# A change to a kernel

A Trainium2 kernel in raw Bass. Each change is traced through the code before it is run; then its result is given, and at the end why.

## The inputs

From the reference program:

~~~python
D_MODEL = 1024
BATCH = 1
SEQ = 256
DEPTH = 2
HEAD_DIM = 64
MIX_WIDTH = D_MODEL
A_HEADS = 4
DIFF_QK_DIM = HEAD_DIM // 2
DIFF_V_DIM = HEAD_DIM
B_HEADS = 6
C_HEADS = 6
DILATED_PATTERNS = ((128, 1), (512, 4), (2048, 16))
Q_BLOCK = 128
ROPE_THETA = 10000.0
D_FF = 2816
CONV_WIDTH = 3
NORM_EPS = 1e-6
SUBLN_EPS = 1e-5
FORGET_BIAS_INIT = 4.0
A_Q = A_HEADS * 2 * DIFF_QK_DIM
A_K = A_HEADS * 2 * DIFF_QK_DIM
A_V = A_HEADS * DIFF_V_DIM
B_W = B_HEADS * HEAD_DIM
C_W = C_HEADS * HEAD_DIM
IN_COLS = A_Q + A_K + A_V + 3 * B_W + 3 * C_W + C_HEADS
GRID_W = 64
EPS = 1e-6
NA_HEADS = 6
NA_WIN_H = 8
NA_WIN_W = 16
A_WIDTH = NA_HEADS * HEAD_DIM
MLA_HEADS = 6
MLA_Q_RANK = 256
MLA_KV_RANK = 128
MLA_NOPE = 64
MLA_ROPE = 32
MLA_QK = MLA_NOPE + MLA_ROPE
MLA_V = 64
B_WIDTH = MLA_HEADS * MLA_V
CONV_GROUPS = 4
CONV_CH = CONV_GROUPS * HEAD_DIM
CONV_W = 3
C_WIDTH = CONV_CH
D_MIX = A_WIDTH + B_WIDTH + C_WIDTH
IN_COLS_2 = sum(IN_SIZES)
N_EXPERTS = 16
EXPERT_FF = 1024
def setup_inputs(seed=0):
    out = dict(first_inputs(seed))
    for name, value in second_inputs(seed + 1).items():
        if name != "x":
            out[name + "_2"] = value
    return out
def setup_inputs(seed=0):
    import zlib
    import numpy as np
    out = dict(_drawn_inputs(seed))
    spreads = {}
    factors = {'g_attn': 3.952,
     'diff_lambda': 3.565,
     'subln_g': 5.825,
     'g_mlp': 3.276,
     'conv_b': 4.23,
     'q_norm_a_2': 3.117,
     'k_norm_a_2': 3.32,
     'cq_norm_2': 3.652,
     'q_norm_b_2': 3.806,
     'k_norm_b_2': 3.653,
     'b_router_2': 8.0}
    for name, (base, spread) in spreads.items():
        noise = np.random.default_rng([zlib.crc32(name.encode()), seed]).standard_normal(out[name].shape)
        drawn = base * np.exp(spread * noise) if base else spread * noise
        out[name] = jnp.asarray(drawn.astype(out[name].dtype))
    for name, factor in factors.items():
        out[name] = (out[name] * factor).astype(out[name].dtype)
    return out
~~~

## The kernel

This version passes the check below. Parts that the changes do not touch are left out, as marked.

~~~python
import math
import numpy as np
import concourse.bass as bass
from concourse import mybir
from contextlib import ExitStack
F32 = mybir.dt.float32
ALU = mybir.AluOpType
ACT = mybir.ActivationFunctionType
AX = mybir.AxisListType
P = 128
T = 256
NC_ = T // P
D = 1024
KD = D // P
# ... lines 15 to 20 left out
FCH = DFF // P
UPT = FCH // 2
# ... lines 23 to 35 left out
SLOTS = 6
TILE = 4096
IN1_ORDER = (0, 1, 2, 3, 4, 5)
LAST_IN = 5
MOD_AT = {3: (4, 5), 4: (6, 7), 5: (8, 9)}
SUM_AT = {2: (4,), 3: (5,), 4: (6, 7), 5: (8, 9)}
FLIPS_AT = {3: (0, 1, 2, 3), 4: (4,), 5: (5, 6)}
MODS = ([(0, i) for i in (0, 2, 1, 3, *range(4, 12))] + [(1, i) for i in range(10)], [(1, 10), (1, 11)])
FAST = 4
HALVED = 3
EARLY = (10, 0)
LAGS = (2, 6)
MOD_BANK = 2
DOWN_BANK = {1: 5, 6: 7, 5: 6, 2: 4, 3: 0, 7: 3, 4: 1}
DOWN_FIRST = (1, 6, 5, 7, 2, 3, 4)
DOWN_NEXT = (1, 2, 6, 5, 7, 3, 4)
DOWN_LAST = (1, 6, 5, 3, 2, 7, 4)
DOWN_SUMS = (0, 1, 2, 3, 5, 4)
DOWN_TAIL = (3, 5, 4)
IN_STEPS = ((1, 0), (2, 0), (1, 1), (2, 1), (6, 0), (7, 0), (5, 0), (3, 0), (4, 0), (6, 1), (7, 1), (5, 1), (3, 1), (4, 1),
            (1, 2), (2, 2), (6, 2), (7, 2), (5, 2), (3, 2), (4, 2))
IN_SUMS = (("t2", 0), ("s1", 0), ("s2", 0), ("t1", 0), ("s3", 0), ("s4", 0), ("t4", 0), ("t3", 1), ("t2", 1), ("t1", 1), ("t4", 1),
           ("t3", 2), ("t2", 2), ("t1", 2), ("t4", 2))
IN_READS = ((2, 0), (6, 0), (7, 0), (2, 1), (5, 0), (3, 0), (4, 0), (6, 1), (7, 1), (5, 1), (3, 1), (4, 1),
            (2, 2), (6, 2), (7, 2), (5, 2), (3, 2), (4, 2))
IN_NEEDS = {1: (), 2: (), 6: ("s2", "t2"), 7: ("s3", "t3"), 5: ("s1", "t1"), 3: ("s4",), 4: ("t4",)}
UP_STEPS = (1, 2, 6, 7, 5, 3, 4)
# ... lines 63 to 68 stand in the diff
def _b1_tiles():
    tiles = MODS_FIRST[:]
    for l in range(DEPTH):
        for i, j in enumerate(IN1_ORDER):
            tiles.append((l, "in", j))
            if l == 0 and i in MOD_AT:
                tiles += [(0, "mod", q) for q in MOD_AT[i]]
        tiles += [(l, "out", j) for j in range(2)]
        late = MODS[l][EARLY[l]:]
        steps = [(l, "up", j) for j in range(UPT)] + [(l, "down", j) for j in range(NDOWN)]
        for n, t in enumerate(steps):
            tiles.append(t)
            if LAGS[l] <= n < len(late) + LAGS[l]:
                tiles.append((late[n - LAGS[l]][0], "mod", late[n - LAGS[l]][1]))
    return tiles
NDOWN = (FCH + 3) // 4
B1_TILES = _b1_tiles()
B1_AT = {t: i for i, t in enumerate(B1_TILES)}
B1_N = len(B1_TILES)
B1_SHIFT = -B1_N % SLOTS
IN2_TILES = ((CQ2, ((1152, 416),)), (0, ((0, 512),)), (512, ((512, 512),)), (1024, ((1024, 128), (1568, 384))),
             (1536, ((1952, 384),)))
IN2_WIDTH = tuple(sum(w for _, w in pieces) for _, pieces in IN2_TILES)
B2_TILES = [("in", i) for i in range(5)] + [("small", 0), ("out", 0), ("out", 1)]
B2_AT = {t: i for i, t in enumerate(B2_TILES)}
B2_HEAD = len(B2_TILES)
G_TILES = 3 * KD
# ... lines 96 to 103 left out
    at = 0
    for name, n in (("E", 384), ("ones", P), ("half", 28), ("lead", 1), ("causal", 384), ("mult", 384), ("tri", T), ("colmask", GRID),
                    ("cosA", 64), ("sinA", 64), ("cosB", 128), ("sinB", 128), ("cosM", 64), ("sinM", 64),
                    ("iota", CAP), ("fold", EXP), ("invN", 6), ("inv64", 24), ("invC", 4), ("inv96", 24), ("invD", 2), ("eps5", 8),
                    ("eps6", 28),
                    ("lam", 4), ("rows64", 2)):
        TAB[name] = (at, n)
        at += n
    return at
NTAB = _tab()
FIRST_TAB = TAB["causal"][0]
C1 = {"g_attn": (0, 8), "g_mlp": (8, 8), "b_mod": (16, 48), "conv_w": (64, 66), "conv_b": (130, 22), "subln": (152, 1)}
NC1 = 153
C2 = {"norm_mix": (0, 8), "norm_ffn": (8, 8), "out_norm": (16, 8), "cq": (24, 2), "ckv": (26, 1), "qn": (27, 1),
      "kn": (28, 1)}
NC2 = 29
NCOLS = 2 * NC1 + 8 + 2 * NC2 + 8
R1 = {"fb": (0, 6), "lam": (6, 128)}
NR1 = 134
R2 = {"qnb": (0, 96), "knb": (96, 96), "router": (192, 16)}
NR2 = 208
NROWS = 2 * NR1 + 2 * NR2
HEADS_AT = {6: 4, 7: 5, 8: 6, 9: 7}
PAIRS1 = [("A", i) for i in range(AH)] + [("B", i) for i in range(BH // 2)] + [("C", i) for i in range(CH // 2)]
NP1 = len(PAIRS1)
FIRST_C = PAIRS1.index(("C", 0))
QK_BLOCK = {"A": (0, 2), "B": (4, 7), "C": (10, 13)}
MAPS2 = NAH + MLH
MIXED = ((0, 384), (HC2, 256), (CQ2, 384))
NEAR = ((0, 0, 0), (1, 1, 128), (2, 2, 256), (6, 3, HC2), (7, 7, HC2 + 128))
# ... lines 134 to 140 stand in the diff
    "b1_diff_sumsq": AH, "b1_diff_rstd": 1, "b1_diff_ready": 1,
    "b1_heads_flipped": 3, "b1_heads_by_dve": 6, "b1_heads_by_act": 7,
    "b1_conv_done": UPT, "b1_up_by_act": (11, 29), "b1_product_ready": UPT,
}
B2_COUNT = {
    "b2_bias_loaded": 16 * 16, "b2_latent_done": 8, "b2_latent_by_act": 4, "b2_latent_by_dve": 4,
    "b2_block_flipped": 5, "b2_block_ready": 5, "b2_x_flipped": 8, "b2_x_by_act": 4, "b2_x_by_dve": 4,
    "b2_out_flipped": 5, "b2_out_by_act": 3, "b2_out_by_dve": 2, "b2_out_done": 6,
    "b2_mix_sumsq": 4, "b2_mix_mean": 2, "b2_mix_rstd": 2,
    "b2_half_in_done": 5, "b2_proj_by_act": 5, "b2_proj_by_dve": 5, "b2_compressed_sumsq": 1,
    "b2_compressed_rstd": 1,
    "b2_key_rope_ready": 1, "b2_head_squared": 2, "b2_head_mean": 2, "b2_head_rstd": 2, "b2_heads_normed": 2,
    "b2_latent_squared": 2, "b2_latent_mean": 2, "b2_latent_rstd": 2, "b2_latent_ready": 1,
    "b2_taps_ready": 1, "b2_shifts_done": 1, "b2_shifts_read": 1,
    "b2_conv_ready": 1, "b2_head_flipped": MLH, "b2_head_ready": MLH,
    "b2_mixed_sumsq": 2, "b2_mixed_rstd": 2,
    "b2_mixed_ready": 1,
    "b2_mixer_added": 4, "b2_ffn_sumsq": 4, "b2_ffn_mean": 2, "b2_ffn_rstd": 2, "b2_ffn_normed": 2,
    "b2_router_done": 2, "b2_router_read": 2,
    "b2_logits_done": 2, "b2_logits_ready": 2, "b2_affinity_exps": 2, "b2_affinity_ready": 2,
    "b2_affinity_flipped": 2, "b2_slots_ready": 1, "b2_slots_flipped": 1, "b2_bias_ready": 1,
}
G_COUNT = {
    "g_dve_step": 5, "g_act_step": 3, "g_chosen": 1, "g_weighted": 1, "g_rows_done": 2, "g_rows_by_dve": 1,
    "g_rows_by_act": 1, "g_weights_flipped": 1, "g_weights_ready": 1, "g_gate_silu": 2, "g_hidden_ready": 2,
    "g_hidden_flipped": 2, "g_hidden_by_dve": 1, "g_hidden_by_act": 1, "g_result_by_act": 1, "g_result_by_dve": 1,
    "g_scatter_done": 4, "g_scatter_added": 4,
# ... lines 168 to 187 left out
    def at(self, name, k):
        if self.turn is None:
            return self.sems[name], k
        per = self.counts[name]
        if name in SHARED_COUNT:
            return self.sems[name], sum(per[:self.turn + self.block]) + k
        return self.sems[name], (sum(per[:self.turn]) if isinstance(per, tuple) else self.turn * per) + k
    def up(self, name=None):
        name = name or self.step
        self.sent[name] = self.sent.get(name, 0) + 1
        self.last = (name, self.sent[name])
        return self.sems[name]
    def own(self):
        return self.at(*self.last)
# ... lines 202 to 207 left out
def two_blocks(nc, a, out):
    ctx = ExitStack()
    with ctx:
        def sb(name, shape):
            return ctx.enter_context(nc.sbuf_tensor(name, shape, F32))
        ring = sb("ring", [P, SLOTS, TILE])
# ... lines 214 to 232 left out
        at = [0]
# ... lines 234 to 344 left out
            seen[b1_slot(t)] += 32 if tile[1] == "up" else 16
# ... lines 346 to 401 left out
        def down_scratch(j):
            if j == NDOWN - 1:
                t1, t2, t4 = qk[:, 6656:7168], spare[:, 1536:2048], spare[:, 2048:2560]
                s1, s2, s4 = spare[:, 2560:2688], spare[:, 2688:2816], wide[:, 5632:5760]
            elif j % 2:
                t1, t2, t4 = hT[:, 0:1024], hT[:, 1024:2048], qk[:, 1024:2048]
                s1, s2, s4 = (qk[:, 5120 + 256 * i:5376 + 256 * i] for i in range(3))
            else:
                t1, t2, t4 = (qk[:, 2048 + 1024 * i:3072 + 1024 * i] for i in range(3))
                s1, s2, s4 = (qk[:, 5888 + 256 * i:6144 + 256 * i] for i in range(3))
                if j == 0:
                    s1, s2, s4 = wide[:, 5632:5888], wide[:, 5888:6144], spare[:, 2560:2816]
            g = down_pairs(j)
            return ([v.rearrange("p (g m) -> p g m", g=g) for v in (t1, t2, t4)],
                    [v.rearrange("p (g t) -> p g t", g=g) for v in (s1, s2, s4)])
# ... lines 417 to 420 left out
            v = hT[:, :].rearrange("p (g e c t) -> p e c g t", g=4, e=2, c=2)
            return [[v[:, e, c, :, :] for e in range(2)] for c in range(2)]
        in_t2 = qk[:, 4096:6144].rearrange("p (g m) -> p g m", g=4)
        in_s1, in_s2, in_s4 = (qk[:, 2560 + N * i:2560 + N * (i + 1)].rearrange("p (g t) -> p g t", g=4) for i in range(3))
        def in_bank(m, r):
            return (2, 0, 3, 1)[IN_STEPS.index((m, r)) % 4]
        def in_done(s, m, r):
            if m == 4:
                return tile_done, b1_used(B1_AT[(1, "in", 2 * r + 1)])
            return s.at("b1_block_done", sum(q != 4 for q, _ in IN_STEPS[:IN_STEPS.index((m, r)) + 1]))
        def up_weights(j):
            v = slot_at(B1_AT[(1, "up", j)]).rearrange("p (g e h f m) -> p e f g h m", g=4, e=2, h=2, f=2)
            return [[v[:, e, f, :, :, :] for e in range(2)] for f in range(2)]
        def up_scratch(j):
            return [qk[:, 2048 * (j % 2) + 1024 * i:2048 * (j % 2) + 1024 * (i + 1)].rearrange("p (g h m) -> p g h m", g=4, h=2)
                    for i in range(2)]
        up_t1, up_t2, up_t4 = (v.rearrange("p (g t) -> p g t", g=4) for v in (qk[:, 5120:5632], sm[:, 2, :], qk[:, 6656:7168]))
        def up_joined(j):
            return (qk[:, 4096:5120] if j % 2 else qk[:, 5632:6656]).rearrange("p (h f t) -> p h f t", h=2, f=2)
        def up_block(s, m, j):
            if m == 4:
                return tile_done, b1_used(B1_AT[(1, "up", j)])
            return s.at("b1_block_done", 18 + 6 * (j - 2) + UP_STEPS.index(m) + 1)
        def up_read(s, m, j):
            if m == 1:
                return s.at("b1_up_by_act", 3 * j - 3)
            return s.at("b1_proj_by_dve", 18 + 6 * (j - 2) + UP_READS.index(m) + 1)
# ... lines 448 to 454 stand in the diff
            return s.at("b1_block_done", (6, 72)[L] + DOWN_LAST.index(m) + 1)
        def r2(l, name):
            o, n = R2[name]
            o += 2 * NR1 + l * NR2
            return rows[:, o:o + n]
        def half1(p, e):
            kind, i = PAIRS1[p]
            qb_, kb_ = QK_BLOCK[kind]
            if kind == "A":
                return dict(q=qb_ + i // 2, k=kb_ + i // 2, at=64 * (i % 2) + 32 * e, n=32, scale=32 ** -0.5, v=B1_V["A"] + HD * i)
            return dict(q=qb_ + i, k=kb_ + i, at=64 * e, n=64, scale=HD ** -0.5, v=B1_V[kind] + HD * (2 * i + e))
        def copied1(s, p, e):
            return s.at(("att_probsT_ready", "b1_probsT_by_dve")[e], p + 1)
        def head_cols(p):
            kind, i = PAIRS1[p]
            return B1_Q[kind] + 2 * HD * i
        def head_block(p):
            kind, i = PAIRS1[p]
            return (2 if kind == "B" else 5) + i
        def map2(m):
            if m < NAH:
                return dict(kind="N", q=qT[:, m // 2, :], k=kN[:, m, :], scale=HD ** -0.5, h=m)
            t = xqk[m % 2]
            return dict(kind="M", q=t[0:MQK, 0:T], k=t[0:MQK, T:2 * T], scale=MQK ** -0.5, h=m - NAH)
        def x_ready(L, c, n):
            if L == 0:
                return sems["b1_mlp_added"], 4 * (DEPTH - 1) + 2 * c + n + 1
# ... lines 482 to 484 left out
        def _(sp):
# ... lines 486 to 499 left out
            half_in(0, slice(0, 4), sems["b1_head_loaded0"])
            half_in(1, slice(0, 4), sems["b1_head_loaded1"])
            sp.wait_ge(tile_done, b1_used(0))
            half_in(2, slice(0, 4), sems["b1_head_loaded2"])
            mod_tile(2)
            mod_tile(3)
            for i in range(HALVED):
                half_in(i, slice(4, 8), arrived[b1_slot(FAST + i)])
# ... lines 508 to 633 left out
        def _(pe):
# ... lines 635 to 682 left out
            for L in range(DEPTH):
                s = Count(sems, L, COUNTS, "dve_step")
                def modulation(q):
# ... lines 686 to 688 left out
                    pe.wait_ge(*s.at("b1_mod_summed", q + 1 - (FAST if L == 0 else 0)))
                    if done or L:
                        pe.wait_ge(*s.at("b1_mod_ready", q))
                    elif q >= 2:
                        pe.wait_ge(*s.at("b1_mod_ready", q - 1))
# ... lines 694 to 700 left out
                def modulation_raw(q):
                    t = q
                    pe.wait_ge(*b1_loaded(t))
                    if q >= 2:
                        pe.wait_ge(*s.at("b1_raw_copied", 2))
# ... lines 706 to 711 left out
                def modulation_col(q):
# ... lines 713 to 716 left out
                    last.then_inc(s.up("b1_mod_col"), 1)
                def bank1(i, c):
                    return (4, 6)[c] if i == 2 else 2 * (i % 2) + c
                def linear1(i, j, c, ks=range(KD)):
# ... lines 721 to 735 left out
                    if c == 0:
                        last.then_inc(s.up("b1_block_done"), 1)
# ... lines 738 to 775 left out
                def gate_sums():
# ... lines 777 to 781 left out
                    last.then_inc(s.up("b1_gate_done"), 1)
                def gate_fold():
                    pe.wait_ge(*s.at("b1_gate_read", 1))
# ... lines 785 to 787 left out
                    last.then_inc(s.up("b1_gate_folded"), 1)
                def score1(p):
# ... lines 790 to 796 left out
                    for c, (o, n) in enumerate(CAUSAL_KEYS):
                        for e in range(2):
                            h = half1(p, e)
                            v = slice(h["at"], h["at"] + h["n"])
# ... lines 801 to 840 left out
                def product1(m, r):
# ... lines 842 to 845 left out
                    for name in IN_NEEDS[m]:
                        key = (name, 0 if name[0] == "s" else r)
                        if key in IN_SUMS:
                            pe.wait_ge(*s.at("b1_summed", IN_SUMS.index(key) + 1))
                    i = IN_STEPS.index((m, r))
                    if i >= 4:
# ... lines 852 to 854 left out
                        else:
                            pe.wait_ge(*s.at("b1_proj_by_dve", IN_READS.index((was, of)) + 1))
# ... lines 857 to 863 left out
                    else:
                        last.then_inc(s.up("b1_block_done"), 1)
                if L == 0:
                    for i, j in enumerate(IN1_ORDER):
                        ks = high if i < HALVED else range(KD)
                        linear1(i, j, 0, ks)
                        if i == LAST_IN:
                            pe.wait_ge(*s.at("b1_mod_ready", 8))
# ... lines 872 to 936 left out
                if L == 0:
                    pe.wait_ge(*s.at("b1_mod_ready", 10))
# ... lines 939 to 992 left out
                def up(j, o, n):
                    wt = slot_at(B1_AT[(L, "up", j)]).rearrange("p (k n) -> p k n", k=KD)
                    for half in (1, 0):
                        for f in range(2):
                            for k in range(KD):
                                w = half * 256 + f * P
                                last = mm(ps[2 * (j % 2) + half][:, f * T + o:f * T + o + n], wt[:, k, w:w + P],
                                          h8[:, k, o:o + n], start=k == 0, stop=k == KD - 1)
                    if o + n == T:
                        last.then_inc(tile_done, 1)
                pe.wait_ge(*b1_loaded(B1_AT[(L, "up", 0)]))
                stream_ready(2 * L + 1, 0)
                pe.wait_ge(*s.at("b1_mix_added", 3))
                up(0, 0, P)
                flip_stream(2 * L + 1, 1)
                pe.wait_ge(*b1_loaded(B1_AT[(L, "up", 1)]))
                pe.wait_ge(*s.at("b1_mix_added", 4))
                up(1, 0, P)
                stream_ready(2 * L + 1, 1)
                up(0, P, P)
                up(1, P, P)
                late = len(MODS[L]) - EARLY[L]
                def up_seven(j):
                    pe.wait_ge(*b1_loaded(B1_AT[(1, "up", j)]))
                    w, h = up_weights(j), in_rows()
                    s1, s2 = up_scratch(j)
                    blocks = {1: (w[0][0], h[0][0]), 2: (w[0][1], h[0][1]), 3: (w[0][1], h[1][1]), 4: (w[1][1], up_t4),
                              5: (s1, up_t1), 6: (s2, up_t2), 7: (w[1][0], h[1][0])}
                    for m in UP_STEPS:
                        if j > 2:
# ... lines 1023 to 1030 stand in the diff
                        for half in range(2):
                            for g in range(4):
                                last = mm(ps[UP_BANK[m]][:, half * P:(half + 1) * P], lhs[:, g, half, :], rhs[:, g, :],
                                          start=g == 0, stop=g == 3)
                        if m == 4:
                            last.then_inc(tile_done, 1)
                        else:
                            last.then_inc(s.up("b1_block_done"), 1)
                for j in range(2, UPT):
                    if j >= UP_WHOLE[L]:
                        up_seven(j)
                    else:
                        pe.wait_ge(*b1_loaded(B1_AT[(L, "up", j)]))
                        pe.wait_ge(*s.at("b1_product_ready", j - 1))
                        up(j, 0, T)
                    if 0 <= j - LAGS[L] < late:
                        modulation(EARLY[L] + j - LAGS[L])
                pe.wait_ge(*s.at("b1_product_ready", UPT - 1))
                def down(m, tiles, begin, end):
                    for j in tiles:
                        if m not in (1, 2):
                            pe.wait_ge(*down_summed(s, L, j))
                        w, r = down_weights(L, j), down_rows(j)
                        (t1, t2, t4), (s1, s2, s4) = down_scratch(j)
                        lhs, rhs = {1: (r[0][0], w[0][0]), 2: (r[0][1], w[1][0]), 3: (s4, w[1][1]), 4: (r[1][1], t4),
                                    5: (s1, t1), 6: (s2, t2), 7: (r[1][0], w[0][1])}[m]
                        for g in range(down_pairs(j)):
# ... lines 1058 to 1061 left out
                pe.wait_ge(*s.at("b1_mod_ready", EARLY[L] + min(late, UPT - 1 - LAGS[L])))
                for j in range(DOWN_TAIL[0]):
                    pe.wait_ge(*b1_loaded(B1_AT[(L, "down", j)]))
                    for m in (DOWN_NEXT if j else DOWN_FIRST):
                        if L and j == 0 and m in (1, 6, 5, 7, 2):
                            pe.wait_ge(*up_read(s, {1: 1, 6: 2, 5: 6, 7: 5, 2: 7}[m], UPT - 1))
                        if j == 0 and m == 2:
                            if L == 0:
                                pe.wait_ge(*s.at("b1_mod_ready", EARLY[L] + UPT - LAGS[L]))
                        if j == 0 and m == 3:
                            pe.wait_ge(*s.at("b1_product_ready", UPT))
                        last = down(m, (j,), j == 0, False)
                    last.then_inc(tile_done, 1)
                    if UPT + j - LAGS[L] < late:
                        modulation(EARLY[L] + UPT + j - LAGS[L])
                for j in DOWN_TAIL:
                    pe.wait_ge(*b1_loaded(B1_AT[(L, "down", j)]))
                for m in DOWN_LAST:
# ... lines 1080 to 1083 left out
                    else:
                        down(m, DOWN_TAIL, False, True).then_inc(s.up("b1_block_done"), 1)
# ... lines 1086 to 1348 left out
        def _(act):
# ... lines 1350 to 1368 left out
            def square(n, c, h):
                v = slice(h * N, (h + 1) * N)
# ... lines 1371 to 1378 left out
            for L in range(DEPTH):
                s = Count(sems, L, COUNTS, "act_step")
                def raw_copy(q):
                    act.wait_ge(tile_done, b1_used(q))
                    if q >= 2:
                        act.wait_ge(*s.at("b1_mod_col", q - 1))
                    av(acc[:, 0, :], ps[RAW_BANK[q]][:, :], ACT.Copy).then_inc(s.up("b1_mod_raw_act"), 1)
                if L == 0:
# ... lines 1387 to 1392 left out
                    av(h8[:, 4:8, 0:P], ps[5][:, :].rearrange("p (k t) -> p k t", k=4), ACT.Copy)\
                        .then_inc(s.up("b1_raw_copied"), 1)
                    act.wait_ge(*s.at("b1_gain_ready", 1))
                    evac_stream(0, 0, 0)
                    raw_copy(2)
                    act.wait_ge(*s.at("b1_gain_ready", 2))
                    act.wait_ge(*s.at("b1_raw_copied", 2))
# ... lines 1400 to 1428 left out
                def gate_copy():
                    act.wait_ge(*s.at("b1_gate_done", 1))
                    av(fsum, ps[5][:, 0:T], ACT.Copy).then_inc(s.up("b1_gate_read"), 1)
# ... lines 1432 to 1441 left out
                if L == 0:
                    for i, j in enumerate(IN1_ORDER):
                        act.wait_ge(*s.at("b1_block_done", i + 1))
# ... lines 1445 to 1502 left out
                act.wait_ge(*s.at("b1_gain_ready", 3 if L == 0 else 0))
# ... lines 1504 to 1506 left out
                def up_copies(j):
                    act.wait_ge(*up_block(s, 1, j))
# ... lines 1509 to 1513 left out
                for j in range(UPT):
                    if UP_WHOLE[L] <= j + 1 < UPT:
# ... lines 1516 to 1520 left out
                if L == DEPTH - 1:
                    act.wait_ge(*s.at("b1_product_ready", UPT))
                    act.wait_ge(sems["gate_bias"], 48)
                    act.dma_start(gfin, a["g_final"].to_broadcast([P, D])).then_inc(sems["gate_bias"], 16)
                if L == 0:
                    act.wait_ge(*s.at("b1_gain_ready", 5))
# ... lines 1527 to 1732 left out
        def _(pool):
            gp = nc.gpsimd
            def inv_root(s, n, inv, eps, name, src=ss, dst=rs, tmp=tmp28):
                gt = nc.gpsimd.tensor_tensor
                gt(tmp[:, 0:n], src[:, 0:n], tb(inv)[:, 0:n], ALU.mult).then_inc(s.up(), 1)
                pool.wait_ge(*s.own())
                gt(tmp[:, 0:n], tmp[:, 0:n], tb(eps)[:, 0:n], ALU.add).then_inc(s.up(), 1)
                pool.wait_ge(*s.own())
                gt(dst[:, 0:n], tmp[:, 0:n], tb("half")[:, 0:n], ALU.pow).then_inc(s.up(name), 1)
            gp.memset(rpad[:, :], 0.0).then_inc(sems["pads_cleared"], 1)
            gp.memset(fgate[:, DEPTH * KD * CH:DEPTH * KD * CH + 32 - CH], 0.0).then_inc(sems["pads_cleared"], 1)
            gp.memset(router[:, DEPTH * KD * EXP:(DEPTH * KD + 1) * EXP], 0.0).then_inc(sems["pads_cleared"], 1)
            pool.wait_ge(sems["first_tab_loaded"], 16)
            stream = Count(sems, None, COUNTS, "b1_rstd")
            def root_stream(n):
                for c in range(2):
                    pool.wait_ge(*stream.at("b1_square_mean", 2 * n + c + 1))
                    gp.tensor_tensor(rsn[:, c:c + 1], sst[:, c:c + 1], tb("half")[:, 0:1], ALU.pow)\
                        .then_inc(stream.up("b1_rstd"), 1)
            root_stream(0)
            for L in range(DEPTH):
                s = Count(sems, L, COUNTS, "pool_step")
                pool.wait_ge(*s.at("b1_diff_sumsq", AH))
                inv_root(s, 8, "inv64", "eps5", "b1_diff_rstd")
                root_stream(2 * L + 1)
                if L == 0:
                    root_stream(2)
                def up_sums(j):
                    w, (s1, s2) = up_weights(j), up_scratch(j)
# ... lines 1762 to 1782 stand in the diff
                return gp.tensor_tensor(dst, src, tb("half")[:, 0:n], ALU.pow)
            for c in range(2):
                pool.wait_ge(sems["fin_mean"], c + 1)
                root(rsn[:, c:c + 1], sst[:, c:c + 1], 1).then_inc(sems["fin_rstd"], 1)
            for L in range(DEPTH):
                s = Count(sems, L, COUNTS, "pool_step", DEPTH)
                for c in range(2):
                    pool.wait_ge(*s.at("b2_mix_mean", c + 1))
                    if L:
                        root(rmix[:, c:c + 1], smq[:, c:c + 1], 1).then_inc(s.up("b2_mix_rstd"), 1)
                    else:
                        root(rsq[:, c:c + 1], smq[:, c:c + 1], 1).then_inc(s.up(), 1)
                        pool.wait_ge(*s.own())
                        gp.tensor_tensor(rmix[:, c:c + 1], rsq[:, c:c + 1], rsn[:, c:c + 1], ALU.mult)\
                            .then_inc(s.up("b2_mix_rstd"), 1)
                pool.wait_ge(*s.at("b2_bias_loaded", 16 * 16))
                cm = tb("colmask").unsqueeze(1).to_broadcast([P, 48, GRID])
                nb = gbuf[:, :].rearrange("p (r j) -> p r j", j=GRID)
                gp.tensor_tensor(nb, nb, cm, ALU.add).then_inc(s.up("b2_bias_ready"), 1)
                pool.wait_ge(*s.at("b2_compressed_sumsq", 1))
                inv_root(s, 4, "invC", "eps6", "b2_compressed_rstd", ssc, rsc)
                for c in range(2):
                    pool.wait_ge(*s.at("b2_head_mean", c + 1))
                    root(rs[:, 12 * c:12 * c + 12], ss[:, 12 * c:12 * c + 12], 12).then_inc(s.up("b2_head_rstd"), 1)
                for q in range(2):
                    pool.wait_ge(*s.at("b2_latent_mean", q + 1))
# ... lines 1809 to 1817 left out
                gp.tensor_tensor(u, u, v0, ALU.mult).then_inc(s.up(), 1)
                pool.wait_ge(*s.own())
                gp.tensor_tensor(cv2[:, :, :], u, tap(2), ALU.mult).then_inc(s.up(), 1)
                gp.tensor_tensor(v0, u, tap(0), ALU.mult).then_inc(s.up(), 1)
                pool.wait_ge(*s.own())
                gp.tensor_tensor(u, u, tap(1), ALU.mult).then_inc(s.up("b2_taps_ready"), 1)
# ... lines 1824 to 1831 left out
        def _(dve):
# ... lines 1833 to 1838 left out
            def rope(s, v, c, g, hw, cos, sin, t1, t2):
# ... lines 1840 to 1845 left out
                tt(v[:, :, 0, :], t1[:, :, 0, :], t2[:, :, 0, :], ALU.subtract).then_inc(s.up(), 1)
# ... lines 1847 to 1889 left out
            for L in range(DEPTH):
                s = Count(sems, L, COUNTS, "dve_step")
                def accumulate(q, ks=range(KD)):
                    l, i = MODS[L][q]
                    t = B1_AT[(l, "mod", i)]
                    dve.wait_ge(*b1_loaded(t))
                    if q >= 2:
                        was, of = MODS[L][q - 2]
                        dve.wait_ge(tile_done, b1_used(B1_AT[(was, "mod", of)]))
                    wt = slot_at(t).rearrange("p (k n) -> p k n", k=KD)
                    if ks[0] == 0:
                        ts(acc[:, q % 2, :], wt[:, 0, :], csil[:, 0:1], None, ALU.mult).then_inc(s.up(), 1)
                    for k in ks[ks[0] == 0:]:
                        dve.wait_ge(*s.own())
                        stt(acc[:, q % 2, :], wt[:, k, :], csil[:, k:k + 1], acc[:, q % 2, :], ALU.mult, ALU.add)\
                            .then_inc(s.up("b1_mod_summed" if k == KD - 1 else None), 1)
                def mod_out(q):
# ... lines 1907 to 1909 left out
                    if L == 0 and q < FAST:
                        b = COL_BANK[q]
                        dve.wait_ge(*s.at("b1_mod_col", q + 1))
                    else:
                        dve.wait_ge(tile_done, b1_used(t))
                    if i // 2 in (2, 5):
                        n = i - 4 if i < 6 else i - 8
                        dve.wait_ge(sems["gate_bias"], 16 if l == 0 else 32 if i < 6 else 48)
                        tt(gates[:, n, :], ps[b][:, :], gates[:, n, :], ALU.add).then_inc(s.up("b1_mod_ready"), 1)
                    else:
                        tt(modc[:, 4 * i:4 * i + 4], ps[b][:, 0:4], cc1(l, "b_mod", 4 * i, 4), ALU.add)\
                            .then_inc(s.up("b1_mod_ready"), 1)
                def ab(l, which, g):
                    dve.wait_ge(*s.own())
                    o = 8 + 24 * which
                    stt(acol[:, 8 * which:8 * which + 8], modc[:, o:o + 8], 1.0, cc1(l, g, 0, 8), ALU.add, ALU.mult)\
                        .then_inc(s.up("b1_gain_ready"), 1)
                    dve.wait_ge(*s.own())
                def raw_copy(q):
                    dve.wait_ge(tile_done, b1_used(q))
                    if q >= 2:
                        dve.wait_ge(*s.at("b1_mod_col", q - 1))
                    cp(acc[:, 1, :], ps[RAW_BANK[q]][:, :]).then_inc(s.up("b1_mod_raw_dve"), 1)
                def half_gain(o):
                    dve.wait_ge(*s.own())
                    stt(acol[:, o:o + 4], modc[:, 8 + o:12 + o], 1.0, cc1(0, "g_attn", o, 4), ALU.add, ALU.mult)\
                        .then_inc(s.up("b1_gain_ready"), 1)
                    dve.wait_ge(*s.own())
                if L == 0:
                    dve.wait_ge(*stream.at("b1_stream_flipped", 4))
                    cp(h8[:, 4:8, P:T], ps[7][:, :].rearrange("p (k t) -> p k t", k=4)).then_inc(s.up("b1_raw_copied"), 1)
# ... lines 1941 to 1951 left out
                    dve.wait_ge(*s.at("b1_raw_copied", 2))
# ... lines 1953 to 1967 left out
                def lam():
                    dve.wait_ge(*s.at("b1_lambda_exps", 1))
                    tt(lamv[:, 0:1], lamv[:, 3:4], lamv[:, 2:3], ALU.subtract).then_inc(s.up(), 1)
# ... lines 1971 to 2030 left out
                def forget_gate():
                    dve.wait_ge(*s.at("b1_gate_folded", 1))
# ... lines 2033 to 2042 left out
                def rows_sum(name):
                    h = in_rows()
                    if name == "s1":
                        dve.wait_ge(*stream.at("b1_stream_by_act", 24))
                        dve.wait_ge(*stream.at("b1_stream_by_dve", 24))
                    elif name == "s3":
                        dve.wait_ge(*s.at("b1_gate_done", 1))
                    else:
                        dve.wait_ge(*s.own())
                    out_, p, q, op = {"s1": (in_s1, h[1][0], h[1][1], ALU.add), "s2": (in_s2, in_s1, h[0][0], ALU.subtract),
                                      "s3": (h[1][0], h[0][0], h[1][0], ALU.subtract),
                                      "s4": (in_s4, h[0][1], in_s2, ALU.subtract)}[name]
                    tt(out_, p, q, op).then_inc(s.up("b1_summed"), 1)
                def weights_sum(name, r):
                    w = in_weights(r)
                    if name == "t1":
                        dve.wait_ge(*in_done(s, 1, r))
                        tt(w[0][0], w[1][1], in_t2, ALU.subtract).then_inc(s.up("b1_summed"), 1)
                    elif name == "t2":
# ... lines 2062 to 2064 left out
                        else:
                            dve.wait_ge(*s.at("b1_summed", 0))
                        tt(in_t2, w[0][1], w[0][0], ALU.add).then_inc(s.up("b1_summed"), 1)
                    elif name == "t3":
                        for n in range(2):
                            dve.wait_ge(*b1_loaded(B1_AT[(1, "in", 2 * r + n)]))
                        tt(w[0][1], w[1][1], w[0][1], ALU.subtract).then_inc(s.up("b1_summed"), 1)
                    else:
                        dve.wait_ge(*in_done(s, 2, r))
                        tt(w[1][0], in_t2, w[1][0], ALU.subtract).then_inc(s.up("b1_summed"), 1)
                def joined(m, r):
                    a_, b_ = slice(2 * r * N, (2 * r + 1) * N), slice((2 * r + 1) * N, (2 * r + 2) * N)
# ... lines 2077 to 2085 left out
                    out_, p, op = {2: (a0, a0, ALU.add), 6: (b0, b0, ALU.add), 7: (a1, b0, ALU.add), 5: (b0, b0, ALU.add),
                                   3: (b0, b0, ALU.add), 4: (a1, a1, ALU.subtract)}[m]
# ... lines 2088 to 2091 left out
                if L == 0:
                    for i, j in enumerate(IN1_ORDER):
                        for q in SUM_AT.get(i, ()):
                            accumulate(q)
# ... lines 2096 to 2116 left out
                else:
                    weights_sum("t2", 0)
                    evac_stream(2, 1, 0)
                    rows_sum("s1")
                    rows_sum("s2")
# ... lines 2122 to 2194 left out
                def conv(j):
                    dve.wait_ge(tile_done, b1_used(B1_AT[(L, "up", j)]))
                    if j >= 2:
                        dve.wait_ge(*silu_done(s, L, j - 2))
                    y = sm[:, j % 2, :].rearrange("p (f t) -> p f t", f=2)
                    gp = ps[2 * (j % 2) + 1][:, :].rearrange("p (f t) -> p f t", f=2)
                    if j >= UP_WHOLE[L]:
                        gp = up_joined(j)[:, 1, :, :]
                    dve.wait_ge(*s.own())
                    for f in range(2):
                        ts(y[:, f, :], gp[:, f, :], cc1(L, "conv_w", 2 * FCH + 2 * j + f), cc1(L, "conv_b", 2 * j + f),
                           ALU.mult, ALU.add).then_inc(s.up(), 1)
                    for tap_, sh in ((1, 1), (0, 2)):
                        dve.wait_ge(*s.own())
                        for f in range(2):
                            stt(y[:, f, sh:T], gp[:, f, 0:T - sh], cc1(L, "conv_w", tap_ * FCH + 2 * j + f),
                                y[:, f, sh:T], ALU.mult, ALU.add)\
                                .then_inc(s.up("b1_conv_done" if (tap_, f) == (0, 1) else None), 1)
                def product(j):
                    dve.wait_ge(*silu_done(s, L, j))
                    v = up_joined(j)[:, 0, :, :] if j >= UP_WHOLE[L] else ps[2 * (j % 2)][:, :].rearrange("p (f t) -> p f t", f=2)
                    tt(prod[:, 2 * j:2 * j + 2, :], pT[:, j % 2, :].rearrange("p (f t) -> p f t", f=2), v, ALU.mult)\
                        .then_inc(s.up("b1_product_ready"), 1)
                def up_rows_sums():
                    h = in_rows()
                    dve.wait_ge(tile_done, b1_used(B1_AT[(1, "up", 1)]))
                    dve.wait_ge(*stream.at("b1_stream_by_act", 32))
                    tt(h[1][0], h[1][1], h[1][0], ALU.subtract).then_inc(s.up("b1_summed"), 1)
                    dve.wait_ge(*s.own())
                    tt(up_t2, h[1][0], h[0][0], ALU.add).then_inc(s.up("b1_summed"), 1)
# ... lines 2225 to 2230 stand in the diff
                    for m in UP_READS:
                        src = ps[UP_BANK[m]][:, 0:T].rearrange("p (h t) -> p h t", h=2)
                        dve.wait_ge(*up_block(s, m, j))
                        if m == 2:
                            dve.wait_ge(*s.at("b1_up_by_act", 3 * j - 3))
                        else:
                            dve.wait_ge(*s.own())
                        if m == 5:
                            tt(y[1][1], src, y[1][0], ALU.add).then_inc(s.up(), 1)
                        if m == 4:
                            tt(y[1][0], y[1][0], src, ALU.subtract).then_inc(s.up("b1_proj_by_dve"), 1)
                        else:
# ... lines 2243 to 2248 stand in the diff
                    dve.wait_ge(*b1_loaded(B1_AT[(L, "down", j)]))
                    if 2 <= j < NDOWN - 1:
                        dve.wait_ge(tile_done, b1_used(B1_AT[(L, "down", j - 2)]))
                    dve.wait_ge(*s.own())
                    tt(s1, r[1][0], r[1][1], ALU.add).then_inc(s.up(), 1)
                    tt(t1, w[0][1], w[0][0], ALU.subtract).then_inc(s.up(), 1)
                    dve.wait_ge(*s.own())
                    tt(s2, s1, r[0][0], ALU.subtract).then_inc(s.up(), 1)
                    tt(t2, w[1][1], t1, ALU.subtract).then_inc(s.up(), 1)
                    tt(r[1][0], r[0][0], r[1][0], ALU.subtract).then_inc(s.up(), 1)
                    tt(w[0][1], w[1][1], w[0][1], ALU.subtract).then_inc(s.up(), 1)
                    dve.wait_ge(*s.own())
                    tt(s4, r[0][1], s2, ALU.subtract).then_inc(s.up(), 1)
                    tt(t4, t2, w[1][0], ALU.subtract).then_inc(s.up("b1_summed"), 1)
                late = len(MODS[L]) - EARLY[L]
                for j in range(UPT):
                    if j == UPT - 1:
# ... lines 2266 to 2271 stand in the diff
                    product(j)
                    if LAGS[L] <= j < late + LAGS[L]:
                        mod_out(EARLY[L] + j - LAGS[L])
                    if j == UPT - 1:
# ... lines 2276 to 2283 stand in the diff
                down_sums(3)
                if L == 0:
                    accumulate(EARLY[L] + UPT)
                    mod_out(EARLY[L] + UPT + 1 - LAGS[L])
                down_sums(5)
                down_sums(4)
                if L == 0:
                    mod_out(EARLY[L] + UPT + 2 - LAGS[L])
                    ab(1, 0, "g_attn")
                    ab(1, 1, "g_mlp")
                both, more, tmp = sm[:, 0, :], sm[:, 1, :], sm[:, 2, :]
                def gated(src, n):
                    dve.wait_ge(*s.own())
                    tt(tmp, src, gates[:, 2 + n, :], ALU.mult).then_inc(s.up(), 1)
                    dve.wait_ge(*s.own())
                def add(c, n, name=None, op=ALU.add):
                    xv = x[:, c, n * N:(n + 1) * N]
                    tt(xv, xv, tmp, op).then_inc(s.up(name), 1)
                def down_done(m):
                    dve.wait_ge(*down_block(s, L, m))
                    return ps[DOWN_BANK[m]][:, :]
                if L == DEPTH - 1:
                    tt(gmix, c2(0, "norm_mix", 0, 8), cols[:, NCOLS - 8:NCOLS], ALU.mult).then_inc(sems["fin_gain"], 1)
                if L == 0:
                    w = in_weights(0)
                    for n in range(2):
                        dve.wait_ge(*b1_loaded(B1_AT[(1, "in", n)]))
                    tt(w[0][1], w[1][1], w[0][1], ALU.subtract).then_inc(s.up("b1_summed"), 1)
# ... lines 2312 to 2339 left out
                add(1, 1, "b1_mlp_added", ALU.subtract)
# ... lines 2341 to 2684 left out
~~~

## The check

Each version is built for the chip and then run in the instruction-level simulator with its race detector on. The run must end, and the outputs must be finite and agree with the reference within bounds. A version can fail by a data race, a semaphore race, a deadlock, NaN or inf, wrong values, a read of memory that it has not written, or a refusal by the build. The simulator fills memory that was never written with NaN and refuses most reads of bytes that still belong to an earlier tile.

## Change 1, to the kernel above

~~~diff
--- before.py
+++ after.py
@@ -63,6 +63,7 @@
 UP_BANK = {1: 5, 2: 7, 6: 6, 7: 4, 5: 3, 3: 0, 4: 1}
 UP_READS = (2, 6, 7, 5, 3, 4)
 UP_WHOLE = (11, 2)
+UP_PARTS = {3: (0, range(0, 3)), 4: (0, range(3, 6)), 5: (0, range(6, 8)), 6: (1, range(0, 4)), 7: (1, range(4, 8))}
 RAW_BANK = (0, 1, 5, 7)
 COL_BANK = (2, 3, 5, 7)
 MODS_FIRST = [(0, "mod", i) for _, i in MODS[0][:FAST]]
@@ -134,7 +135,7 @@
 FAR = ((3, 4, CQ2), (4, 5, CQ2 + 128), (5, 6, CQ2 + 256))
 B1_COUNT = {
     "b1_out_done": 3, "b1_mix_added": 4, "b1_mlp_added": 4, "b1_mod_raw_act": (2, 0), "b1_mod_raw_dve": (2, 0),
-    "b1_mod_col": (4, 0), "b1_mod_summed": (18, 2), "b1_mod_ready": (22, 2), "b1_gain_ready": (5, 0), "b1_raw_copied": (1, 0), "b1_block_done": (12, 78), "b1_summed": (7, 25), "b1_up_summed": (0, 36), "b1_gate_done": 1, "b1_gate_read": 1, "b1_gate_folded": 1,
+    "b1_mod_col": (4, 0), "b1_mod_summed": (18, 2), "b1_mod_ready": (22, 2), "b1_gain_ready": (5, 0), "b1_raw_copied": (1, 0), "b1_block_done": (12, 78), "b1_summed": (7, 43), "b1_up_summed": (0, 36), "b1_gate_done": 1, "b1_gate_read": 1, "b1_gate_folded": 1,
     "b1_proj_by_act": 6, "b1_proj_by_dve": (6, 72), "b1_rotated": 2, "b1_qk_flipped": 8,
     "b1_qk_ready": 8, "b1_forget_abs": 1, "b1_forget_log": 1, "b1_forget_ready": 1, "b1_cumsum_done": 1,
     "b1_cumsum_ready": 4, "b1_diff_done": AH, "b1_probsT_by_dve": NP1, "b1_lambda_dots": 1, "b1_lambda_exps": 1,
@@ -448,7 +449,7 @@
         def silu_done(s, L, j):
             return s.at("b1_up_by_act", j + 1 if L == 0 else 3 * j + (1 if j < UPT - 1 else -1))
         def down_summed(s, L, j):
-            return s.at("b1_summed", (0, 19)[L] + DOWN_SUMS.index(j) + 1)
+            return s.at("b1_summed", (0, 37)[L] + DOWN_SUMS.index(j) + 1)
         def down_block(s, L, m):
             if m == 4:
                 return tile_done, b1_used(B1_AT[(L, "down", NDOWN - 1)])
@@ -1023,8 +1024,10 @@
                             pe.wait_ge(*up_read(s, m, j - 1))
                         elif m == 5:
                             pe.wait_ge(*s.at("b1_product_ready", 2))
-                        if m in (6, 7, 3):
-                            pe.wait_ge(*s.at("b1_up_summed", 4 * (j - 2) + {6: 2, 7: 3, 3: 4}[m]))
+                        if m in (6, 3):
+                            pe.wait_ge(*s.at("b1_summed", 2 * j + 15 + {6: 1, 3: 2}[m]))
+                        if m in (7, 5):
+                            pe.wait_ge(*s.at("b1_up_summed", 4 * (j - 2) + {7: 4, 5: 2}[m]))
                         if j == 2 and m in (6, 7, 5, 4):
                             pe.wait_ge(*s.at("b1_summed", 15 + {7: 1, 6: 2, 5: 3, 4: 4}[m]))
                         lhs, rhs = blocks[m]
@@ -1762,21 +1765,13 @@
                     pool.wait_ge(*b1_loaded(B1_AT[(1, "up", j)]))
                     if j >= 4:
                         pool.wait_ge(tile_done, b1_used(B1_AT[(1, "up", j - 2)]))
-                    gp.tensor_tensor(s1, w[1][0], w[1][1], ALU.add).then_inc(s.up("b1_up_summed"), 1)
-                    pool.wait_ge(*s.own())
-                    gp.tensor_tensor(s2, s1, w[0][0], ALU.subtract).then_inc(s.up("b1_up_summed"), 1)
-                    gp.tensor_tensor(w[1][0], w[0][0], w[1][0], ALU.subtract).then_inc(s.up("b1_up_summed"), 1)
-                def up_last_sum(j):
-                    w, (s1, s2) = up_weights(j), up_scratch(j)
-                    pool.wait_ge(*up_block(s, 2, j))
-                    pool.wait_ge(*s.own())
-                    gp.tensor_tensor(w[0][1], w[0][1], s2, ALU.subtract).then_inc(s.up("b1_up_summed"), 1)
+                    for g in (slice(0, 2), slice(2, 4)):
+                        gp.tensor_tensor(s1[:, g, :, :], w[1][0][:, g, :, :], w[1][1][:, g, :, :], ALU.add).then_inc(s.up("b1_up_summed"), 1)
+                    for g in (slice(0, 2), slice(2, 4)):
+                        gp.tensor_tensor(w[1][0][:, g, :, :], w[0][0][:, g, :, :], w[1][0][:, g, :, :], ALU.subtract)\
+                            .then_inc(s.up("b1_up_summed"), 1)
                 for j in range(UP_WHOLE[L], UPT):
-                    if j == 2:
-                        up_sums(2)
-                    up_last_sum(j)
-                    if j + 1 < UPT:
-                        up_sums(j + 1)
+                    up_sums(j)
                 s.end()
             stream.end()
             def root(dst, src, n):
@@ -2225,6 +2220,14 @@
                     dve.wait_ge(*s.own())
                     tt(up_t1, h[1][1], up_t2, ALU.subtract).then_inc(s.up("b1_summed"), 1)
                     tt(up_t4, up_t2, h[0][1], ALU.subtract).then_inc(s.up("b1_summed"), 1)
+                def up_second(j):
+                    w, (s1, s2) = up_weights(j), up_scratch(j)
+                    dve.wait_ge(*s.at("b1_up_summed", 4 * (j - 2) + 2))
+                    tt(s2, s1, w[0][0], ALU.subtract).then_inc(s.up("b1_summed"), 1)
+                def up_fourth(j):
+                    w, (s1, s2) = up_weights(j), up_scratch(j)
+                    dve.wait_ge(*s.own())
+                    tt(w[0][1], w[0][1], s2, ALU.subtract).then_inc(s.up("b1_summed"), 1)
                 def up_join(j):
                     v = up_joined(j)
                     y = [[v[:, :, f, c * P:(c + 1) * P] for c in range(2)] for f in range(2)]
@@ -2243,6 +2246,12 @@
                             out_, p = {2: (y[0][0], y[0][0]), 6: (y[0][1], y[0][1]), 7: (y[1][0], y[0][1]),
                                        5: (y[0][1], y[0][1]), 3: (y[0][1], y[0][1])}[m]
                             tt(out_, src, p, ALU.add).then_inc(s.up("b1_proj_by_dve"), 1)
+                        if m == 2:
+                            up_fourth(j)
+                            if j in UP_PARTS:
+                                accumulate(*UP_PARTS[j])
+                        if m == 5 and j + 1 < UPT:
+                            up_second(j + 1)
                 def down_sums(j):
                     w, r = down_weights(L, j), down_rows(j)
                     (t1, t2, t4), (s1, s2, s4) = down_scratch(j)
@@ -2266,6 +2275,7 @@
                         down_sums(0)
                     if L and j == 1:
                         up_rows_sums()
+                        up_second(2)
                     if j >= UP_WHOLE[L]:
                         up_join(j)
                     conv(j)
@@ -2276,8 +2286,6 @@
                         down_sums(1)
                     if L == 0 and j < late:
                         accumulate(EARLY[L] + j)
-                    if L == 1 and 3 <= j < 3 + 2 * late:
-                        accumulate((j - 3) // 2, range(4) if j % 2 else range(4, KD))
                 if L == 0:
                     mod_out(EARLY[L] + UPT - LAGS[L])
                 down_sums(2)
~~~

### Trace

1. The hunks, in order.
- `UP_PARTS` is added: j 3, 4, 5 carry accumulation q=0 with k 0-2, 3-5, 6-7. j 6, 7 carry q=1 with k 0-3, 4-7.
- `b1_summed` for block 1 goes from 25 to 43.
- The base in `down_summed` goes from 19 to 37.
- In `up_seven`, PE blocks 6 and 3 wait on `b1_summed`, and blocks 7 and 5 on `b1_up_summed`.
- Pool now forms only s1 and the new w[1][0], each in two g halves. `up_last_sum` is gone.
- DVE gains `up_second` (s2) and `up_fourth` (w[0][1] in place).
- `up_join` calls `up_fourth(j)` and the part accumulation after m=2, and `up_second(j+1)` after m=5.
- `up_second(2)` follows `up_rows_sums()` at j=1.
- The old end-of-loop accumulation is removed.

2. Pool counts. Each `up_sums(j)` sends four increments of `b1_up_summed`: two for s1, two for w[1][0]. With j=2..10 that is 36, the declared count. At j=2, s1 is complete at 2 and w[1][0] at 4; at j=6, at 18 and 20; at j=10, at 34 and 36. PE waits `4 * (j - 2) + {7: 4, 5: 2}[m]`, which gives those numbers. Block 5 takes s1 and block 7 takes w[1][0], so both waits name the right product.

3. Does Pool overwrite w[1][0] while its own s1 sum still reads it? The wait between them is gone. The same partitions are involved, and the Trainium skill (GPSIMD Engine Reference) says that core k starts instruction N+1 when it finishes its share of N, and core k serves the same 16 partitions in both. Each core therefore reads its w[1][0] before it writes it. How the detector treats this pair is not stated; a small doubt remains.

4. Reuse of s1 and s2. For j>=4 Pool waits `b1_used` of up tile j-2 before it rewrites s1. That tile's last PE block is m=4, after 6 and 5. PE block 6 also waited for `up_second(j-2)`, so the DVE read of the old s1 is finished too. `up_second(j)` waits `b1_up_summed` 4(j-2)+2, so it inherits the same order for s2. DVE's own old read of s2, in `up_fourth(j-2)`, precedes PE block 3 through its wait wherever that wait is right. At j=10 the tile in question is 8, so the check of that wait belongs to step 7.

5. The DVE chain inside `up_join`. `up_fourth(j)` follows the m=2 read, which waited for `up_block(s, 2, j)`, so PE's raw read of w[0][1] is over. s2 came from `up_second(j)` earlier on DVE, and `s.own()` waits for a later DVE increment. After m=5 `up_second(j + 1)` becomes the last increment, so the next `s.own()` at m=3 covers the preceding y[0][1] write as well. Operands are all F32 in SBUF apart from the bank read, which is a single PSUM input. Nothing fails here.

6. Accumulation parts. mod 10 is placed after up 6, and mod 11 after up 7. Six slots back from mod 10 is up 1; six back from mod 11 is up 3. DVE first wants mod 10 at j=3 and mod 11 at j=6, when those users are finished or can finish without DVE's current part. The chunks 3+3+2 and 4+4 each reach k=7 once, so `b1_mod_summed` gets 2. `mod_out` starts at j=6, after q=0 ended at j=5. No cycle appears. PE block 6 of j also waits for `up_second(j)`, called for j > 2 in join j-1 after that join's m=5, which PE issued earlier.

7. `b1_summed` numbering in block 1. `IN_SUMS` has 15 entries and `up_rows_sums` brings four, 16 to 19 by the waits on 15+1..4. `up_second(2)` is 20, `up_fourth(2)` 21, `up_second(3)` 22, `up_fourth(3)` 23. The formula `2 * j + 15 + {6: 1, 3: 2}[m]` gives 20, 21, 22, 23. At j=6 it gives 28 and 29, matching. At j=9, `up_second(9)` is 34, `up_fourth(9)` 35, and `up_second(10)` is 36 inside join 9; PE block 6 of j=10 waits 36, right.
Does the last trip keep the pattern? The DVE loop reads `if j == UPT - 1:` then `down_sums(0)`, and only afterwards `if j >= UP_WHOLE[L]: up_join(j)`. `down_sums(0)` ends with `tt(t4, t2, w[1][0], ...).then_inc(s.up("b1_summed"), 1)`, one increment. So at j=10 `down_sums(0)` makes value 37, and `up_fourth(10)` inside `up_join(10)` makes 38.
PE block 3 of j=10 waits 2*10+15+2 = 37. The increment from `down_sums(0)` satisfies it before `up_fourth(10)` has been issued.

8. Is PE block 3 of j=10 held by anything else until `up_fourth(10)` finishes? Its other visible wait is `up_read(s, m, j - 1)`, a read from join 9. Block 7 needs `b1_up_summed` 36 and block 5 needs 34, both from Pool. Block 6 needs 36 on `b1_summed`, from join 9. PE never waits for a DVE action of join 10 before block 3. DVE meanwhile issues `tt(w[0][1], w[0][1], s2, ALU.subtract)` on up tile 10's ring slot, after PE block 2. PE block 3 reads the same w[0][1] through `3: (w[0][1], h[1][1])`. The write and the read have no edge between them. If PE is late the value happens to be right; if early it is the raw weight. Either way nothing orders them.

9. The step 4 remainder: block 3 of tile 8 waits 33, which is `up_fourth(8)`, so s2's reuse at j=10 is ordered. Only trip 10 is misnumbered.

10. The down side. `down_summed(s, 1, 0)` waits 38, now met by `up_fourth(10)`, later on DVE than `down_sums(0)`, so it is merely late. `down_sums(1)` is 39 and the expected 37+1+1 = 39. The total is 15+4+18+6 = 43, equal to the declared count, so neither the bookkeeping at the end nor the waits hang. The semaphore has DVE as its sole source in a fixed order, so this is not an ambiguous wait.

11. Scratch beside it: `down_sums(0)` writes qk columns 2048 to 5119, the s1/s2 pair of j=9 and `up_joined(9)`. DVE read PE blocks 6 and 5 of j=9 in join 9 before that, and `up_second(10)` uses columns 0 to 2047. No extra fault shows there.

12. Ranking. The missing edge at j=10 between the DVE write of w[0][1] and the PE read exists on every schedule. The Pool overlap of step 3 is a weak possibility and would fall in the same class. Counts balance, so no deadlock is expected. The forecast is a data race on up tile 10's weights in block 1, with possible wrong values only behind it.

Verdict before the run: it fails with a data race (chance of passing: 4 in 100).

### Result

The version failed with a data race.

~~~text
RaceCondition: Single-core race (core 0)
WRITE(ring) without proper synchronization with prior op READ(ring) which is PE instruction #1982, but this WRITE is only synchronized with PE instructions through #1953.
Prior Instruction I-3053 :  PE Matmult out=[dt.float32@ps0_set+128:[[512, 128], [1, 128]]] in=[dt.float32@hT_set+384:[[2048, 128], [1, 128]], dt.float32@ring_set+21248:[[24576, 128], [1, 128]]] start_tensor_calc=True stop_tensor_calc=False tile_size=(128, 128) tile_position=(0, 0) 
Current Instruction I-8105 : DVE TensorTensor wait:S[b1_proj_by_dve]>=73 out=[dt.float32@ring_set+20992:[[24576, 128], [1024, 4], [256, 2], [1, 128]]] in=[dt.float32@ring_set+20992:[[24576, 128], [1024, 4], [256, 2], [1, 128]], dt.float32@extra_set+1024:[[10240, 128], [1, 1024]]] op=AluOpType.subtract  update:S[b1_summed]++1
~~~

## Trying a fix

Steps 7 and 8: `b1_proj_by_dve` 73 is 6 + 67, the m=2 read of join 10, so I-8105 is `up_fourth(10)`. I-3053, on ps0 with h[1][1], is block 3, released by `down_sums(0)` at 37. Its wait must be 38.

~~~diff
--- before.py
+++ after.py
@@ -1026,5 +1026,5 @@
                             pe.wait_ge(*s.at("b1_product_ready", 2))
                         if m in (6, 3):
-                            pe.wait_ge(*s.at("b1_summed", 2 * j + 15 + {6: 1, 3: 2}[m]))
+                            pe.wait_ge(*s.at("b1_summed", 2 * j + 15 + {6: 1, 3: 3 if j == UPT - 1 else 2}[m]))
                         if m in (7, 5):
                             pe.wait_ge(*s.at("b1_up_summed", 4 * (j - 2) + {7: 4, 5: 2}[m]))
~~~

Block 3 of j=10 now waits for 38, the increment of `up_fourth(10)`, which itself needs only PE block 2, issued earlier, so no cycle forms. The total stays 43, and down tile 0 waiting for 38 is safe. Pool's overlap had already run for earlier trips without a report. The remaining risk is a fault in the down phase, which the first run did not reach. Chance of passing: 90 in 100.

The patched version passed the check.

The run confirms that waiting for 38 puts block 3 of j=10 behind `up_fourth(10)`; the patched version was not run on a chip. The fault is cured, and no part of the change is lost. `down_summed` still names 38 for down tile 0 although its sum is 37; PE has by then already waited for 38 at block 3 of up tile 10, so that wait holds nothing back. Calling `down_sums(0)` after `up_fourth(10)`, with the wait of block 3 put back to 37, would make both numbers exact.

Two statements in the forecast are too strong. `up_fourth(10)` needs more than PE block 2: the m=2 read before it also waits for `s.at("b1_up_by_act", 3 * j - 3)`, and `down_sums(0)`, ahead of it on DVE, waits for down tile 0 to load. And the first run had passed the down phase of block 0; it had not finished the one of block 1.

## Why change 1 failed

The deciding rule: where one engine raises a semaphore in a fixed order, as DVE does `b1_summed`, a wait for a count orders the increments up to that number before it, and no later one. Before the change, block 3 waited on Pool's `b1_up_summed`, which `down_sums(0)` does not raise. A chip would be exposed too (not run): the Trainium skill's architecture overview calls unsynchronized concurrent access to the same memory a real hazard.

The trace in hindsight. Steps 7 and 8 decided it, and both hold: the numbering of the last trip, then the search for any other wait on join 10. The doubt in step 3, Pool writing `w[1][0]` after its unwaited s1 sums, is settled for the checker: the patched version keeps those lines and passed. The chip side rests on the core map, not on that pass. The start value 15 rests on the order of `weights_sum` and `rows_sum` calls that are partly left out; the printed `IN_SUMS` and the waits at 15+1 to 15+4 agree with it.

To carry over. When new increments join a shared counted semaphore, number them in the issue order of every trip, including the increments that a special case such as `j == UPT - 1` puts between them, and compare each with the value its reader waits for.
